# A change to a kernel

A Trainium2 kernel in raw Bass. Each change is traced through the code before it is run; then its result is given, and at the end why.

## The inputs

From the reference program:

~~~python
D_MODEL = 1024
BATCH = 1
SEQ = 512
DEPTH = 2
N_A = DEPTH // 2
N_B = DEPTH - N_A
N_VRES = max(N_A - 1, 0)
HEAD_DIM = 64
N_HEADS = D_MODEL // HEAD_DIM
D_FF = 4 * D_MODEL
DECAY_LORA = 64
AAA_LORA = 64
MV_LORA = 32
GATE_LORA = 160
Q_BLOCK = 128
N_MOD = 6
NORM_EPS = 1e-6
GN_EPS = 64e-5
L2_EPS = 1e-12
DEPTH_2 = 1
DN_HEADS = 8
DN_HEAD_DIM = 128
DN_WIDTH = DN_HEADS * DN_HEAD_DIM
CONV_K = 5
CHUNK = 64
MLA_HEADS = 8
Q_LORA = 512
KV_LORA = 256
NOPE_DIM = 128
ROPE_DIM = 64
V_DIM = 128
QK_DIM = NOPE_DIM + ROPE_DIM
MLA_WIDTH = MLA_HEADS * V_DIM
ROPE_THETA = 10000.0
N_EXPERTS = 16
CAPACITY_FACTOR = 2
D_EXPERT = 1024
N_BRANCHES = 2
EPS = 1e-6
IN_SPLITS = (3 * DN_WIDTH,
             DN_WIDTH,
             2 * DN_HEADS,
             2 * DN_HEADS,
             Q_LORA,
             KV_LORA,
             ROPE_DIM,
             N_BRANCHES * D_MODEL)
N_IN = sum(IN_SPLITS)
_drawn_inputs = setup_inputs
def setup_inputs(seed=0):
    out = dict(first_inputs(seed))
    for name, value in second_inputs(seed + 1).items():
        if name != "x":
            out[name + "_2"] = value
    return out
def setup_inputs(seed=0):
    import zlib
    import numpy as np
    out = dict(_drawn_inputs(seed))
    spreads = {}
    factors = {'rw_w1': 8.0,
     'rw_w2': 8.0,
     'rw_kk': 5.01,
     'rw_ka': 4.448,
     'rw_lnw': 4.926,
     'rw_lnb': 8.0,
     'kv_norm_g': 8.0,
     'kv_mod_b': 8.0,
     'kv_kg': 8.0,
     'fx_qg': 8.0,
     'final_g': 2.766,
     'b_mod_2': 3.941,
     'g_mix_2': 5.59,
     'a_log_2': 2.767,
     'dn_o_gain_2': 7.481,
     'q_gain_2': 8.0,
     'w_uq_2': 4.487,
     'kv_gain_2': 8.0,
     'g_ffn_2': 4.936}
    for name, (base, spread) in spreads.items():
        noise = np.random.default_rng([zlib.crc32(name.encode()), seed]).standard_normal(out[name].shape)
        drawn = base * np.exp(spread * noise) if base else spread * noise
        out[name] = __import__('jax').numpy.asarray(drawn.astype(out[name].dtype))
    for name, factor in factors.items():
        out[name] = (out[name] * factor).astype(out[name].dtype)
    return out
~~~

## The kernel

This version passes the check below. Parts that the changes do not touch are left out, as marked.

~~~python
import numpy as np
from contextlib import ExitStack
import concourse.bass as bass
from concourse import mybir
F32 = mybir.dt.float32
I32 = mybir.dt.int32
ALU = mybir.AluOpType
ACT = mybir.ActivationFunctionType
AX = mybir.AxisListType.X
P = 128
T = 512
D = 1024
KT = 8
EXPM05 = float(np.exp(-0.5))
MUL, ADD, SUB = ALU.mult, ALU.add, ALU.subtract
COPY, SQUARE, EXP, LN = ACT.Copy, ACT.Square, ACT.Exp, ACT.Ln
class Count:
    def __init__(self):
        self.n, self.at, self.known = 0, {}, False
# ... lines 20 to 27 left out
        self.at[key] = self.n
# ... lines 29 to 40 left out
class Engine:
    def __init__(self, e):
        self.e, self.passed = e, {}
    def wait_ge(self, sem, value):
        if value > self.passed.get(id(sem), 0):
            self.passed[id(sem)] = value
            self.e.wait_ge(sem, value)
    def tt(self, o, x, y, op):
        return self.e.tensor_tensor(o, x, y, op)
    def ts(self, o, x, s1, s2, op0, op1):
        return self.e.tensor_scalar(o, x, s1, s2, op0, op1) if op1 is not None else self.e.tensor_scalar(o, x, s1, None, op0)
    def stt(self, o, x, s, y, op0, op1, **kw):
        return self.e.scalar_tensor_tensor(out=o, in0=x, scalar=s, in1=y, op0=op0, op1=op1, **kw)
    def mm(self, o, l, r, start, stop):
        return self.e.matmul(o, l, r, start=start, stop=stop, skip_group_check=True)
    def tr(self, o, i, ident):
        return self.e.transpose(o, i, ident)
    def act(self, o, i, func, scale=1.0, bias=0.0, accum=None):
        if accum is not None:
            return self.e.activation(o, i, func, bias=bias, scale=scale, accum_out=accum)
        return self.e.activation(o, i, func, bias=bias, scale=scale)
# ... lines 62 to 102 left out
def consts():
    j = np.arange(128)[:, None]
    i = np.arange(128)[None, :]
    out = {"ident": (i == j), "incl": (j <= i), "ones": np.ones((128, 128)),
           "blk": (i // 64 == j // 64),
           "neg": np.where(i <= j, 0.0, -1e30)}
# ... lines 109 to 129 left out
    both = lambda lower, upper: np.where(up, upper, lower)
# ... lines 131 to 153 left out
        self.sems, self.at, self.first = sems, {}, first
# ... lines 155 to 161 left out
        before, self.held[k] = self.held[k], key
        self.count[k] += 16 * parts
        self.at[key] = (k, self.count[k])
# ... lines 165 to 169 left out
def program(nc, a, out):
    ctx = ExitStack()
    with ctx:
# ... lines 173 to 176 left out
        s_pe, s_dv, s_ac, s_gp = new_sem("pe_done"), new_sem("dve_done"), new_sem("act_done"), new_sem("pool_done")
        npe, ndv, nac, ngp = Count(), Count(), Count(), Count()
# ... lines 179 to 183 left out
        X = sb("X", 4096)
# ... lines 185 to 190 left out
        ARENA = 29248
        A = sb("A", ARENA)
# ... lines 193 to 229 left out
        def C(name, n=128):
            k = CON[name] * 128
            return con[:, k:k + n]
# ... lines 233 to 235 left out
        class Carve:
            def __init__(self, at=0):
                self.at = at
            def __call__(self, n):
                self.at += n
                assert self.at <= ARENA, self.at
                return A[:, self.at - n:self.at]
# ... lines 243 to 261 left out
        rowb, sqb, rstd, rowp = SM[:, 0:1024], SM[:, 1024:2048], SM[:, 2048:2560], A[:, 4096:4608]
        xtok = A[:, 0:4096].rearrange("p (t d) -> p t d", t=4)
# ... lines 264 to 267 left out
        def pe_start(pe):
            pe.wait_ge(s_in, 32)
            pe.wait_ge(s_x, 16)
            for k in range(KT):
                if k >= 4:
                    pe.wait_ge(s_ac, nac["x", k - 4])
                for t in range(4):
                    m = pe.tr(BK[k % 4][:, t * 128:t * 128 + 128], xtok[:, t, k * 128:k * 128 + 128], C("ident"))
# ... lines 276 to 297 left out
        def dv_mod_group(dv, key, g, cc, acc, before):
            for hf in range(2):
# ... lines 300 to 302 left out
                for j in range(4):
                    c = cact[:, cc + 4 * hf + j:cc + 4 * hf + j + 1]
                    if hf == 0 and j == 0:
                        if before:
                            dv.wait_ge(*before)
                        m = dv.ts(acc, v[:, j, :], c, None, MUL, None)
# ... lines 309 to 320 left out
        def dv_mod_end(dv, key, o, n, bias):
            dv.wait_ge(s_ac, nac["rowsum", key, n // 512 - 1])
            dv.tt(o, o, bias, ADD).then_inc(s_dv, ndv("mod", key))
# ... lines 324 to 329 left out
        def pe_mod(pe, key, n, bc, after, late=0):
            yield from idle(late)
            pe.wait_ge(*after)
            for g in range(n // 512):
# ... lines 334 to 338 left out
                for j in range(4):
                    m = pe.tr(BK[bc][:, 128 * j:128 * j + 128], mod_acc(g)[:, j * 128:(j + 1) * 128], C("ident"))
# ... lines 341 to 343 left out
        def ac_mod(ac, key, o, n, bc, late=0):
            yield from idle(late)
            for g in range(n // 512):
# ... lines 347 to 349 left out
                for j in range(4):
                    b = BK[bc][:, 128 * j:128 * j + 128]
                    m = ac.act(b, b, COPY, accum=o[:, 4 * g + j:4 * g + j + 1])
# ... lines 353 to 397 left out
        SQ8 = A[:, 16384:20480].rearrange("p (k t) -> p k t", k=8)
# ... lines 399 to 421 left out
        def ac_squares(ac, key, n, gain=None):
# ... lines 423 to 442 left out
        def pe_spin(pe, b, n):
            for _ in range(n):
                pe.tr(BK[b][:, 0:128], C("ident"), C("ident"))
        def ac_rstd(ac, key, b, eps=EPS):
            ac.wait_ge(s_pe, npe["ss", key])
            ac.act(rstd, BK[b][:, :], LN, scale=1.0 / D, bias=eps).then_inc(s_ac, nac())
            ac.wait_ge(s_ac, nac.n)
            ac.act(rstd, rstd, EXP, scale=-0.5).then_inc(s_ac, nac("rstd", key))
# ... lines 451 to 458 left out
        def ac_ss(ac, key, src, nk, o):
# ... lines 460 to 468 left out
            ac.act(o, o, EXP, scale=-0.5).then_inc(s_ac, nac("rstd", key))
        def dv_ss(dv, key, src, nk, o, inv_n, eps, b):
# ... lines 471 to 476 left out
            dv.ts(o, BK[b][:, :], inv_n, eps, MUL, ADD).then_inc(s_dv, ndv("var", key))
# ... lines 478 to 484 left out
        def ac_normed(ac, key, o3, gain, sh):
            for k in range(KT):
                ac.wait_ge(s_dv, ndv["nx", key, k])
                ac.act(o3[:, k, :], o3[:, k, :], ACT.Identity, scale=gain[:, k:k + 1], bias=sh[:, k:k + 1]).then_inc(s_ac, nac("nm", key, k))
        def dv_gain(dv, o, g, sc):
            dv.wait_ge(s_dv, ndv.n)
            dv.ts(o, sc, 1.0, None, ADD, None).then_inc(s_dv, ndv())
# ... lines 492 to 528 left out
        def dv_residual(dv, key, gate, n=KT):
# ... lines 530 to 560 left out
        def dv_mix(dv):
            for k in range(KT):
                dv.wait_ge(s_ac, nac["nm", "mix0", k])
                dv.tt(xx3[:, k, 1:T], h3[:, k, 0:T - 1], h3[:, k, 1:T], SUB).then_inc(s_dv, ndv())
                dv.ts(xx3[:, k, 0:1], h3[:, k, 0:1], -1.0, None, MUL, None).then_inc(s_dv, ndv("xx", k))
# ... lines 566 to 569 left out
            for i, (src, dst, j, c) in enumerate(((0, 0, 1, slice(0, 64)), (0, 0, 4, slice(64, 128)), (1, 1, 5, slice(0, 128)), (2, 2, 5, slice(0, 32)))):
                n = c.stop - c.start
                mu = col("rw_mu", 8 * j, 8).unsqueeze(2).broadcast_to([P, 8, n])
                dv.tt(low_mu[dst][:, :, c], w[src][:, :, c], mu, MUL).then_inc(s_dv, ndv("lm", i))
# ... lines 574 to 577 left out
            dv.ts(omka, col("rw_ka", 0, 8), -1.0, 1.0, MUL, ADD).then_inc(s_dv, ndv("mixed"))
# ... lines 579 to 610 left out
        def dv_mod0(dv, r):
            g, acc = 4 + r, M0[r % 2]
            for t in range(8):
# ... lines 614 to 618 left out
                if t == 0:
                    dv.wait_ge(*((s_pe, npe["row0", r - 2]) if r >= 2 else (s_dv, ndv["mixed"])))
                    m = dv.ts(acc, v, c, None, MUL, None)
# ... lines 622 to 746 left out
        def ac_prep(ac, ct):
# ... lines 748 to 757 left out
            ac.act(Lw, Lw, EXP, scale=-1.0).then_inc(s_ac, nac())
            n = nac.n
            ac.wait_ge(s_dv, ndv["za", ct])
            ac.act(Ab, Ab, EXP, scale=-1.0).then_inc(s_ac, nac())
            ac.wait_ge(s_ac, n)
            ac.act(Lw, Lw, LN, bias=1.0).then_inc(s_ac, nac())
            yield
            ac.wait_ge(s_ac, nac.n)
            ac.act(Lw, Lw, EXP, scale=-1.0).then_inc(s_ac, nac("lw", ct))
            ac.act(KKb, Kb, COPY, scale=col("rw_kk", ct)).then_inc(s_ac, nac("kk", ct))
            yield
            ac.act(Ab, Ab, LN, bias=1.0).then_inc(s_ac, nac())
            yield
            ac.wait_ge(s_ac, nac.n)
            ac.act(Ab, Ab, EXP, scale=-1.0).then_inc(s_ac, nac("ab", ct))
# ... lines 773 to 777 left out
            ac.act(Fs[ct % 3], c8(Lb)[:, :, 63], EXP, scale=-DECAY).then_inc(s_ac, nac("f", ct))
            ac.act(t1, t1, EXP, scale=DECAY).then_inc(s_ac, nac("e2", ct))
# ... lines 780 to 783 left out
            ac.act(t0, t0, EXP, scale=-0.5).then_inc(s_ac, nac("kinv", ct))
# ... lines 785 to 787 left out
            ac.act(t0, Lb, EXP, scale=-DECAY).then_inc(s_ac, nac("e1", ct))
            yield
            ac.wait_ge(s_ac, nac.n)
            ac.act(Lb, Lb, EXP, scale=DECAY).then_inc(s_ac, nac("e3", ct))
# ... lines 792 to 800 left out
        def dv_prep(dv, ct):
# ... lines 802 to 809 left out
            dv.ts(Lw, BK[2][:, :], col("rw_w0", ct), -40.0, ADD, ALU.max).then_inc(s_dv, ndv("zw", ct))
            dv.wait_ge(s_pe, npe["a2", ct])
            dv.ts(Ab, BK[3][:, :], col("rw_a0", ct), -40.0, ADD, ALU.max).then_inc(s_dv, ndv("za", ct))
# ... lines 813 to 820 left out
            dv.ts(t0, BK[3][:, :], 1e-24, None, ALU.max, None).then_inc(s_dv, ndv("kmax", ct))
# ... lines 822 to 827 left out
            dv.ts(Lw, Ab, col("rw_ka", ct), omka[:, ct:ct + 1], MUL, ADD).then_inc(s_dv, ndv())
# ... lines 829 to 960 left out
        def dv_scores(dv, ct):
# ... lines 962 to 977 left out
            dv.ts(XI, of16(AM)[:, :, 0:16], parity(0), None, MUL, None).then_inc(s_dv, ndv())
# ... lines 979 to 1113 left out
        def ac_post(ac, ct):
# ... lines 1115 to 1125 left out
            ac.act(t2, t2, EXP, scale=-0.5).then_inc(s_ac, nac("yr", ct))
            yield from idle(3)
            ac.wait_ge(s_dv, ndv["yn", ct])
            ac.act(Yb, Yb, ACT.Identity, scale=col("rw_lnw", ct), bias=col("rw_lnb", ct)).then_inc(s_ac, nac("yl", ct))
            yield from idle(11)
        def dv_post(dv, ct):
# ... lines 1132 to 1136 left out
            dv.ts(t2, BK[3][:, :], 1.0 / 64, 64e-5, MUL, ADD).then_inc(s_dv, ndv("yv", ct))
# ... lines 1138 to 1177 left out
        def dv_rwkv(dv):
# ... lines 1179 to 1187 left out
            dv.ts(g1, mod0[:, 16:24], 1.0, None, ADD, None).then_inc(s_dv, ndv("g1", "wo0"))
# ... lines 1189 to 1225 left out
        hid = kt(A[:, 0:16384], 32)
        lo, hi = slice(0, 256), slice(256, 512)
        hT2, hT3, hT1 = kt(A[:, 16384:20480], 16), kt(A[:, 20480:24576], 16), kt(H[:, :], 16)
        xT = [A[:, 20480 + 1024 * n:21504 + 1024 * n].rearrange("p (k t) -> p k t", k=4) for n in range(4)]
        SW = [[A[:, 24576 + 512 * n:25088 + 512 * n] for n in range(4)],
              [A[:, 26624 + 512 * n:27136 + 512 * n] for n in range(3)] + [rstd]]
        UA, VA = A[:, 28160:28416], A[:, 28416:28672]
# ... lines 1233 to 1306 left out
        def ac_mlp(ac, l, sh, *streams):
# ... lines 1308 to 1310 left out
            for n, s in enumerate((lo, hi)):
                ac.act(rstd[:, s], BK[7][:, s], LN, scale=1.0 / D, bias=EPS).then_inc(s_ac, nac())
                ac.wait_ge(s_ac, nac.n)
                ac.act(rstd[:, s], rstd[:, s], EXP, scale=-0.5).then_inc(s_ac, nac("rstd", key, n))
            for k in range(KT):
                ac.wait_ge(s_dv, ndv["nx", key, k])
                ac.act(h3[:, k, lo], h3[:, k, lo], ACT.Identity, scale=gs[:, k:k + 1], bias=sh[:, k:k + 1]).then_inc(s_ac, nac("nm", key, 0, k))
            for k in range(4):
                ac.wait_ge(s_gp, ngp["nx", key, k])
                ac.act(h3[:, k, hi], h3[:, k, hi], ACT.Identity, scale=gs[:, k:k + 1], bias=sh[:, k:k + 1]).then_inc(s_ac, nac("nm", key, 1, k))
# ... lines 1321 to 1354 left out
        def dv_sums(dv, l, i, S=SW):
# ... lines 1356 to 1368 left out
        def dv_unite(dv, l, g, i, j, far, gate=None, res=None, o3=hid, U=(UA, VA)):
# ... lines 1370 to 1415 left out
        def dv_mlp(dv, l, g, mod, *streams):
# ... lines 1417 to 1423 left out
            for k in range(4, 8):
                dv.wait_ge(s_gp, ngp["nx", key, k])
                dv.ts(h3[:, k, hi], h3[:, k, hi], gs[:, k:k + 1], mod[:, 24 + k:25 + k], MUL, ADD).then_inc(s_dv, ndv("nm", key, 1, k))
# ... lines 1427 to 1434 left out
            dv.ts(g1, mod[:, 40:48], 1.0, None, ADD, None).then_inc(s_dv, ndv("g1", "mlp" + l))
# ... lines 1436 to 1449 left out
            woven(both(), *streams)
        PROJ = ((1, 0, 4), (5, 0, 4), (2, 0, 3), (3, 0, 3), (2, 3, 4), (3, 3, 4), (6, 0, 4), (7, 0, 4), (4, 0, 4))
        def room(S, T, U):
            return ([[S[:, 2048 * n + 512 * m:2048 * n + 512 * m + 512] for m in range(4)] for n in range(2)],
                    [T[:, 1024 * n:1024 * n + 1024].rearrange("p (k t) -> p k t", k=4) for n in range(4)],
                    (U[:, 0:256], U[:, 256:512]))
        WO0_ROOM = room(A[:, 0:4096], A[:, 4096:8192], A[:, 8192:8704])
        def sp_sevens(sp, key, w, parts=range(4)):
            for i in parts:
                load(sp, ("mw", key, i), *[(1024 * n, (0, P), (8, 128), rows128(w[:, 512 * n + 128 * i:512 * n + 128 * i + 128])) for n in range(2)])
        def pe_sevens(pe, key, src3, there_, rm):
            S, T, _ = rm
            rhs = {1: src3[:, 0:4, lo], 2: src3[:, 4:8, lo], 3: src3[:, 4:8, hi], 4: T[3], 5: T[0], 6: T[1], 7: T[2]}
            for i in range(4):
                k, there = ring["mw", key, i]
                pe.wait_ge(ring.sems[k], there)
                for p, k0, k1 in PROJ if i == 0 else [(p, 0, 4) for p in SEVEN]:
                    if i:
                        pe.wait_ge(*((s_ac, nac["r1", key, i - 1]) if p == 1 else (s_dv, ndv["ev", key, i - 1, p])))
                    if p in (3, 5, 6, 7):
                        pe.wait_ge(*((s_gp, ngp["S", key, i]) if key == "wo0" and i < 2 else (s_dv, ndv["S", key, i])))
                        w = q4(S[i % 2][{5: 0, 6: 1, 7: 2, 3: 3}[p]])
                    else:
                        w = q4(quarter(key, i, {1: 0, 2: 1, 4: 3}[p]))
                    for kk in range(k0, k1):
                        if i == 0 and p <= 3:
                            there_(kk + (0 if p == 1 else 4))
                        elif i == 0:
                            pe.wait_ge(s_dv, ndv["T", key, p])
                        m = pe.mm(BK[BANK[p]][:, lo], w[:, kk, :], rhs[p][:, kk, :], kk == 0, kk == 3)
                    if k1 == 4:
                        if p == 4:
                            npe.mark_next("free", "mw", key, i)
                        m.then_inc(s_pe, npe("pr", key, i, p))
                    yield
        def ac_sevens(ac, key, rm, norm=None):
            for i in range(4):
                if i:
                    ac.wait_ge(s_dv, ndv["ua", key, i - 1])
                ac.wait_ge(s_pe, npe["pr", key, i, 1])
                ac.act(rm[2][0], BK[BANK[1]][:, lo], COPY).then_inc(s_ac, nac("r1", key, i))
                if i and norm:
                    ac_squares(ac, norm, 2 * i - 2)
                    ac_squares(ac, norm, 2 * i - 1)
            if norm:
                ac.ln_exp()
                ac_squares(ac, norm, 6)
                ac_squares(ac, norm, 7)
        def dv_near(dv, key, src3, rm):
            for k in (0, 2):
                m = dv.tt(rm[1][0][:, k:k + 2, :], src3[:, k:k + 2, hi], src3[:, k:k + 2, lo], SUB)
                m.then_inc(s_dv, ndv() if k == 0 else ndv("T", key, 5))
                yield
        def dv_far(dv, key, src3, rm):
            T = rm[1]
            b12, b21, b22 = src3[:, 0:4, hi], src3[:, 4:8, lo], src3[:, 4:8, hi]
            dv.wait_ge(s_dv, ndv["T", key, 5])
            dv.tt(T[1], b22, T[0], SUB).then_inc(s_dv, ndv("T", key, 6))
            dv.tt(T[2], b22, b12, SUB).then_inc(s_dv, ndv("T", key, 7))
            dv.wait_ge(s_dv, ndv["T", key, 6])
            dv.tt(T[3], b21, T[1], SUB).then_inc(s_dv, ndv("T", key, 4))
        def dv_sevens(dv, key, rm, **kw):
            for i in range(4):
                dv_unite(dv, key, i, i, i, 4, U=rm[2], **kw)
                if i < 2:
                    dv_sums(dv, key, i + 2, rm[0])
        cv = Carve()
        KZ, VV_, QZ = cv(8192), cv(4096), cv(8192)
        HQ = cv(4096)
        kz, qz = [v.rearrange("p (h t) -> p h t", h=16) for v in (KZ, QZ)]
        vt, hq3 = VV_.rearrange("p (t d) -> p t d", t=4), kt(HQ)
        gT = h3
        NF = cv(512)[0:16, :]
        LF, FA, FE = [cv(64) for _ in range(3)]
        nbs = [cv(512) for _ in range(2)]
        v3 = lambda v: v.rearrange("p (t h) -> p t h", t=4)
        lf3 = v3(LF)
        Eu = [HQ[:, 512 * n:512 * n + 512] for n in range(4)]
        PTu = [HQ[:, 2048 + 512 * n:2560 + 512 * n] for n in range(4)] + [cv(512) for _ in range(3)]
        SCB = [BK[b] for b in (5, 2, 0, 1)]
# ... lines 1530 to 1535 stand in the diff
            return v.unsqueeze(1).broadcast_to([P, 4, 16])
        def sp_tok(sp, key, w, n):
            for n0 in range(0, n, 512):
                for hf in range(2):
                    load(sp, ("tk", key, n0, hf), (0, (0, P), (4, 512), rows128(w[hf * 512:hf * 512 + 512, n0:n0 + 512])))
        def pe_tok(pe, key, src3, n, banks, emptied, between=None):
            i = 0
            for n0 in range(0, n, 512):
                sl = [ring["tk", key, n0, hf] for hf in range(2)]
                for t in range(4):
                    if i >= len(banks):
                        pe.wait_ge(*emptied(i - len(banks)))
                    for k in range(8):
                        s, there = sl[k // 4]
                        pe.wait_ge(ring.sems[s], there)
                        if i == 0 and k == 4 and between:
                            between()
                        m = pe.mm(BK[banks[t % len(banks)]][:, :], src3[:, k, t * 128:t * 128 + 128], wv(s, 0, (0, P), (4, 512))[:, k % 4, :], k == 0, k == 7)
                    if t == 3:
                        npe.mark_next("free", "tk", key, n0, 0)
                        npe.mark_next("free", "tk", key, n0, 1)
                    m.then_inc(s_pe, npe("tk", key, i))
                    i += 1
                    yield
        def sp_small(sp, key, w, n):
            load(sp, ("sm", key), (0, (0, P), (8, n), rows128(w)))
        def pe_small(pe, key, n, b):
            k, there = ring["sm", key]
            pe.wait_ge(ring.sems[k], there)
            v = wv(k, 0, (0, P), (8, n))
            for t in range(4):
                for kk in range(8):
                    m = pe.mm(BK[b][:, t * n:t * n + n], h3[:, kk, t * 128:t * 128 + 128], v[:, kk, :], kk == 0, kk == 7)
            npe.mark_next("free", "sm", key)
            m.then_inc(s_pe, npe("sm", key))
        def pe_headnorm(pe, key, j):
            pe.wait_ge(s_ac, nac["hsq", key, j])
            pe.mm(BK[3][:, :], C("blk"), nbs[j % 2], True, True).then_inc(s_pe, npe("hss", key, j))
        def pe_headproj(pe, key, src3, normed, last=True):
            j = 0
            for _ in pe_proj(pe, key, src3, KT, D, (0, 1, 2), lambda j: (s_dv, ndv["hn", key, j]), normed=normed):
                if j:
                    pe_headnorm(pe, key, j - 1)
                j += 1
            if last:
                pe_headnorm(pe, key, 7)
        def ac_headproj(ac, key):
            for j in range(9):
                if j:
                    nb = nbs[(j - 1) % 2]
                    ac.wait_ge(s_pe, npe["hss", key, j - 1])
                    ac.act(nb, BK[3][:, :], LN, scale=1.0 / 64, bias=EPS).then_inc(s_ac, nac())
                    ac.wait_ge(s_ac, nac.n)
                    ac.act(nb, nb, EXP, scale=-0.5).then_inc(s_ac, nac("hr", key, j - 1))
                if j < 8:
                    ac.wait_ge(s_pe, npe["pj", key, j])
                    if j >= 2:
                        ac.wait_ge(s_dv, ndv["hn", key, j - 2])
                    ac.act(nbs[j % 2], BK[j % 3][:, :], SQUARE).then_inc(s_ac, nac("hsq", key, j))
        def dv_headproj(dv, key, dst, gain):
            for j in range(8):
                dv.wait_ge(s_ac, nac["hr", key, j])
                for i, h in enumerate(half):
                    m = dv.stt(dst[h, 2 * j + i, :], BK[j % 3][h, :], gain[h, :], nbs[j % 2][h, :], MUL, MUL)
                    m.then_inc(s_dv, ndv() if i == 0 else ndv("hn", key, j))
        UNITS = [(ct, u) for ct in range(8) for u in (((0, 3, 0),), ((1, 3, 0),), ((0, 2, 0), (0, 0, 384)), ((1, 2, 0), (1, 0, 384)), ((0, 1, 0), (1, 1, 256)))]
        NU = len(UNITS)
        def sp_fox(sp):
            run(sp_proj(sp, "k", a["kv_w"][:, 0:1024], KT, D))
            sp_tok(sp, "v", a["kv_w"][:, 1024:2048], D)
            sp_small(sp, "f", a["kv_w"][:, 2048:2064], 16)
            sp_sevens(sp, "og", a["fx_wqg"][:, 1024:2048])
            run(sp_proj(sp, "q", a["fx_wqg"][:, 0:1024], KT, D))
            sp.wait_ge(s_ac, nac["nf"])
            sp.wait_ge(s_gp, ngp["kz"])
            for hd in range(16):
                r = 64 - 64 * (hd % 2)
                sp.dma(kz[r:r + 1, hd, :], NF[hd:hd + 1, :]).then_inc(s_gate, 16)
            sp_sevens(sp, "wo1", a["fx_wo"])
        def pe_fox(pe):
            pe.wait_ge(s_dv, ndv["ev", "0", 19, 7])
            pe_squares(pe, "kv", 7)
            pe_spin(pe, 6, 18)
            pe_headproj(pe, "k", h3, "kv", last=False)
            run(pe_tok(pe, "v", h3, D, (4, 5, 6, 7), lambda i: (s_ac, nac["v1", i]), lambda: pe_headnorm(pe, "k", 7)))
            pe.wait_ge(s_ac, nac["v1", 6])
            pe_small(pe, "f", 16, 6)
            pe.wait_ge(s_ac, nac["v1", 7])
            pe.wait_ge(s_dv, ndv["hn", "k", 7])
            for j, _ in enumerate(pe_sevens(pe, "og", hq3, lambda k: pe.wait_ge(s_ac, nac["nm", "mix1", k]), OG_ROOM)):
                if j == 12:
                    pe.wait_ge(s_dv, ndv["lf"])
                    for i in range(4):
                        m = pe.mm(BK[6][0:16, 128 * i:128 * i + 128], lf3[:, i, :], C("incl"), i == 0, True)
                        if i < 3:
                            pe.mm(BK[6][0:16, 128 * i + 128:512], lf3[:, i, :], C("ones", 1).broadcast_to([P, 384 - 128 * i]), i == 0, False)
                    m.then_inc(s_pe, npe("F"))
            pe.wait_ge(s_dv, ndv["res", "og", 7])
            pe_headproj(pe, "q", hq3, "mix1", last=False)
            pe.wait_ge(s_dv, ndv["hn", "k", 7])
            pe.wait_ge(s_gp, ngp["qz"])
            pe.wait_ge(s_gate, 256)
            for n in range(-3, NU + 2):
                if n + 3 < NU:
                    pe_score(pe, n + 3)
                if n == -3:
                    pe_headnorm(pe, "q", 7)
                if 0 <= n < NU:
                    pe_weights(pe, n)
                if n == NU:
                    joined = pe_sevens(pe, "wo1", gT, lambda k: pe.wait_ge(s_dv, ndv["o1", k]), WO1_ROOM)
                    next(joined)
                if n >= 2 and n % 5 == 1:
                    pe_values(pe, n // 5 - 1)
            run(joined)
        def pe_score(pe, n):
            ct, subs = UNITS[n]
# ... lines 1653 to 1663 stand in the diff
            b = BK[3 + n % 2]
            pe.wait_ge(s_dv, ndv["dg", n, "u"])
            if n >= 2:
                pe.wait_ge(s_ac, nac["pu", n - 2])
            for h, qt, o in subs:
                for k in range(qt + 1):
                    c = slice(o + 128 * k, o + 128 * k + 128)
                    m = pe.tr(b[:, c], Eu[n % 4][:, c], C("ident"))
            m.then_inc(s_pe, npe("tu", n))
        def pe_values(pe, ct):
            if ct >= 2:
                pe.wait_ge(s_dv, ndv["o1", ct - 2])
            pe.wait_ge(s_ac, nac["pu", 5 * ct + 4])
            turned = [(PTu[n % 7], s) for n in range(5 * ct, 5 * ct + 5) for s in UNITS[n][1]]
            for q in range(4):
                for k in range(q + 1):
                    for pt, (h, qt, o) in turned:
                        if qt == q:
                            hd = 2 * ct + h
                            m = pe.mm(BK[6 + ct % 2][half[h], qt * 128:qt * 128 + 128], vt[:, k, hd * 64:hd * 64 + 64],
                                      pt[:, o + 128 * k:o + 128 * k + 128], k == 0, k == qt)
            m.then_inc(s_pe, npe("ou", ct))
        def ac_fox(ac, sh):
            ac_norm(ac, "kv", modk[:, 0:8])
            ac_normed(ac, "mix1", hq3, gsq, sh)
            ac_headproj(ac, "k")
            for i in range(8):
                ac.wait_ge(s_pe, npe["tk", "v", i])
                ac.act(vt[:, i % 4, i // 4 * 512:i // 4 * 512 + 512], BK[4 + i % 4][:, :], COPY).then_inc(s_ac, nac("v1", i))
            ac.wait_ge(s_dv, ndv["fa"])
            ac.act(FE, FA, ACT.Abs).then_inc(s_ac, nac())
            ac.wait_ge(s_ac, nac.n)
            ac.act(FE, FE, EXP, scale=-1.0).then_inc(s_ac, nac())
            ac.wait_ge(s_ac, nac.n)
            ac.act(FE, FE, LN, bias=1.0).then_inc(s_ac, nac("fe"))
            ac_sevens(ac, "og", OG_ROOM)
            ac.wait_ge(s_pe, npe["F"])
            ac.act(NF, BK[6][0:16, :], COPY, scale=-1.0).then_inc(s_ac, nac("nf"))
            for j in range(4):
                for t in (j, j + 4):
                    ac.wait_ge(s_dv, ndv["res", "og", t])
                    ac.act(gT[:, t, :], gT[:, t, :], ACT.Sigmoid).then_inc(s_ac, nac("og", t))
            ac.ln_exp()
            ac_headproj(ac, "q")
            for n in range(-3, NU):
                if n + 3 < NU:
                    ac_exp(ac, n + 3)
                if n >= 0:
                    ac.wait_ge(s_pe, npe["tu", n])
                    if n >= 7:
                        ac.wait_ge(s_pe, npe["ou", (n - 7) // 5])
                    ac.act(PTu[n % 7], BK[3 + n % 2][:, :], COPY).then_inc(s_ac, nac("pu", n))
        def ac_exp(ac, n):
            ct, subs = UNITS[n]
            if n >= 4:
                ac.wait_ge(s_pe, npe["tu", n - 4])
# ... lines 1720 to 1726 stand in the diff
            dv_gain(dv, gsq, col("norm_mix_g1", 0, 8), mod1[:, 8:16])
            for k in range(KT):
                dv.tt(hq3[:, k, :], x3[:, k, :], rstd, MUL).then_inc(s_dv, ndv("nx", "mix1", k))
            dv.ts(qgain, col("fx_qg"), 0.125, None, MUL, None).then_inc(s_dv, ndv())
            dv_headproj(dv, "k", kz, col("kv_kg"))
            dv.wait_ge(s_ac, nac["nm", "mix1", 7])
            run(dv_near(dv, "og", hq3, OG_ROOM))
            dv_far(dv, "og", hq3, OG_ROOM)
            dv_sums(dv, "og", 0, OG_ROOM[0])
            dv_sums(dv, "og", 1, OG_ROOM[0])
            dv.wait_ge(s_pe, npe["sm", "f"])
            dv.tt(v3(FA), v3(BK[6][:, 0:64]), bc4(col("kv_fb", 0, 16)), ADD).then_inc(s_dv, ndv("fa"))
            dv.wait_ge(s_ac, nac["fe"])
            dv.wait_ge(s_dv, ndv.n)
            dv.ts(FA, FA, 0.0, None, ALU.min, None).then_inc(s_dv, ndv())
            dv.wait_ge(s_dv, ndv.n)
            dv.tt(LF, FA, FE, SUB).then_inc(s_dv, ndv("lf"))
            dv_sevens(dv, "og", OG_ROOM, o3=gT, res="og")
            dv_headproj(dv, "q", qz, qgain)
            def ahead():
                yield from idle(25)
                dv.wait_ge(s_pe, npe["su", 19])
                for i in range(2):
                    dv_sums(dv, "wo1", i, WO1_ROOM[0])
                    yield from idle(3)
                dv.wait_ge(s_dv, ndv["o1", 3])
                yield from dv_near(dv, "wo1", gT, WO1_ROOM)
            first = ahead()
            for n in range(-3, NU + 3):
                if n + 3 < NU:
                    dv_max(dv, n + 3)
                if 0 <= n + 2 < NU:
                    dv_diagonal(dv, n + 2)
                next(first, None)
                if n >= 3 and (n - 3) % 5 == 4:
                    ct = (n - 3) // 5
                    dv.wait_ge(s_pe, npe["ou", ct])
                    dv.tt(gT[:, ct, :], BK[6 + ct % 2][:, :], gT[:, ct, :], MUL).then_inc(s_dv, ndv("o1", ct))
            dv.wait_ge(s_dv, ndv["o1", 7])
            dv_far(dv, "wo1", gT, WO1_ROOM)
            dv.ts(g1, mod1[:, 16:24], 1.0, None, ADD, None).then_inc(s_dv, ndv("g1", "wo1"))
            dv.wait_ge(s_dv, ndv.n)
            dv_sevens(dv, "wo1", WO1_ROOM, gate=g1, res="wo1")
        def dv_max(dv, n):
            ct, subs = UNITS[n]
# ... lines 1772 to 1786 stand in the diff
                m = dv.ts(e, e, s[:, 4 * i + 2:4 * i + 3], None, MUL, None)
                m.then_inc(s_dv, ndv("dg", n, "u") if i == len(subs) - 1 else ndv())
        def gp_fox(gp):
            gp_squares(gp, "kv")
            gp.wait_ge(s_pe, npe["pr", "0", 31, 4])
            gp.wait_ge(s_gp, ngp.n)
            for i, h in enumerate((half[1], half[0])):
# ... lines 1794 to 1799 stand in the diff
                m.then_inc(s_gp, ngp() if i == 0 else ngp("qz"))
                gp.wait_ge(s_gp, ngp.n)
        cv = Carve()
        OD = cv(4096)
        od3 = kt(OD)
        step8 = lambda v: v.rearrange("p (s h) -> p s h", s=8)
        BE, GG2, GCs, EG, NEG, EKS, BEK, TA, TB = [step8(cv(64)) for _ in range(9)]
        EGL = [step8(cv(64)) for _ in range(2)]
        win = a["w_in_2"]
        ea = mods[:, 185:201]
        QKs = [pair8(cv(1024)) for _ in range(3)]
        DNRs = [pair8(cv(1024)) for _ in range(2)]
        tok8 = lambda v: v.rearrange("p (s d) -> p s d", s=8)
        VTs, KTs, OOs = [[tok8(cv(1024)) for _ in range(2)] for _ in range(3)]
        DTTs = [c8(cv(512)) for _ in range(2)]
        DTM, DAM = cv(512), cv(512)
        DT, DA = c8(DTM), c8(DAM)
        DXI, DXTMP = DTM[:, 0:256].rearrange("p (i c) -> p i c", i=16), DTM[:, 256:320]
        EB = pair8(cv(1024))
        E_, DG_ = c8(cv(512)), c8(cv(512))
        O_, OQ = cv(512), cv(512)
        RWs = [[cv(512) for _ in range(3)] for _ in range(2)]
        SSs = [[cv(128) for _ in range(2)] for _ in range(2)]
        XS2, U2s = cv(128), [cv(128) for _ in range(2)]
        PB = SM[:, 0:516]
        geps, EPS2 = mods[:, 176:184], mods[:, 222:223]
        R1_, V2_, SQG = A[:, 25600:26112], A[:, 26112:26624], A[:, 28672:29184]
        ggs = mods[:, 209:217]
        cw = col("conv_w_2", 0, 120).rearrange("p (c j) -> p c j", c=24)
        def dcon(name, off=0, rows=slice(0, P)):
            k = CON[name] * 128 + off
            return con[rows, k:k + 64]
        def dover8(name, off=0):
            return dcon(name, off).unsqueeze(1).broadcast_to([P, 8, 64])
        def chunk_of(n, s):
            return 7 - s if n else s
        def sp_gates(sp):
            sp_small(sp, "ba", win[:, 4096:4128], 32)
        def pe_gates(pe):
            pe.wait_ge(s_dv, ndv["ev", "1", 19, 7])
            pe_squares(pe, "final1", 7)
            pe_spin(pe, 6, 18)
        def pe_ba(pe):
            k, there = ring["sm", "ba"]
            pe.wait_ge(ring.sems[k], there)
            v = wv(k, 0, (0, P), (8, 32)).rearrange("p k (i r h) -> p k i r h", i=2, r=2)
            ba = BK[4][:, 0:128].rearrange("p (s i h) -> p s i h", s=8, i=2)
            for s in range(8):
                for kk in range(8):
                    for n, h in enumerate(half):
                        c = chunk_of(n, s)
                        m = pe.mm(ba[h, s, :, :], h3[:, kk, c * 64:c * 64 + 64], v[:, kk, :, n, :], kk == 0, kk == 7)
            npe.mark_next("free", "sm", "ba")
            m.then_inc(s_pe, npe("sm", "ba"))
        def pe_gates2(pe):
            pe.wait_ge(s_dv, ndv["gg"])
            of_half = [C("iota")[:, n:n + 1].broadcast_to([P, 128]) for n in (66, 67)]
            for n, c in enumerate((C("d_incl"), C("blk"), *of_half)):
                m = pe.mm(BK[5][:, 64 * n:64 * n + 64], c, GG2, True, True)
            m.then_inc(s_pe, npe("gc"))
        def ac_gates(ac):
            ac.act(geps, col("final_g", 0, 8), SQUARE).then_inc(s_ac, nac())
            ac.wait_ge(s_ac, nac.n)
            ac.act(geps, geps, LN, bias=EPS).then_inc(s_ac, nac())
            ac.wait_ge(s_ac, nac.n)
            ac.act(geps, geps, EXP, scale=0.5).then_inc(s_ac, nac())
            ac.wait_ge(s_ac, nac.n)
            for k in range(KT):
                if k == 6:
                    ac.ln_exp()
                ac_squares(ac, "final1", k, geps)
            ac_rstd(ac, "final1", 7, EPS2)
            for k in range(KT):
                ac.wait_ge(s_dv, ndv["nx", "mix2", k])
                ac.act(h3[:, k, :], h3[:, k, :], ACT.Identity, bias=mod2[:, k:k + 1]).then_inc(s_ac, nac("nm", "mix2", k))
            ac.act(ea, col("a_log_2", 0, 16), EXP).then_inc(s_ac, nac("ea"))
        def ac_gates2(ac):
            ba = BK[4][:, 0:128].rearrange("p (s i h) -> p s i h", s=8, i=2)
            yield from idle(10)
            ac.wait_ge(s_dv, ndv["ta"])
            ac.act(TB, TA, ACT.Abs).then_inc(s_ac, nac())
            ac.wait_ge(s_ac, nac.n)
            ac.act(TB, TB, EXP, scale=-1.0).then_inc(s_ac, nac())
            ac.wait_ge(s_ac, nac.n)
            ac.act(TB, TB, LN, bias=1.0).then_inc(s_ac, nac("tb"))
# ... lines 1885 to 1888 left out
            for n in range(2):
                ac.act(EGL[n], gc[:, 2 + n, :, :], EXP).then_inc(s_ac, nac() if n == 0 else nac("egl"))
            ac.wait_ge(s_dv, ndv["eks"])
            ac.act(EKS, EKS, EXP).then_inc(s_ac, nac("eks"))
            ac.wait_ge(s_ac, nac["gcs"])
            ac.act(EG, GCs, EXP).then_inc(s_ac, nac("eg"))
# ... lines 1895 to 1904 left out
        def dv_gates2(dv):
# ... lines 1906 to 1921 left out
            dv.ts(NEG, EG, -1.0, None, MUL, None).then_inc(s_dv, ndv())
# ... lines 1923 to 1938 left out
        def gp_xnormed(gp, hd):
            yield from idle(20)
            for k in {5: (0, 1, 2), 6: (3, 4, 5), 7: (6, 7)}.get(hd, ()):
# ... lines 1942 to 1944 left out
                gp.ts(x3[:, k, :], x3[:, k, :], col("final_g", k), None, MUL, None).then_inc(s_gp, ngp("xf", k))
# ... lines 1946 to 1990 left out
        def dv_dfetch(dv, hd):
# ... lines 1992 to 1994 left out
            for i in range(3):
# ... lines 1996 to 2001 left out
                dv.ts(RW[i], PB[:, 0:512], cw[:, 8 * i + hd, 0:1], None, MUL, None).then_inc(s_dv, ndv())
# ... lines 2003 to 2041 left out
        def ac_dprep(ac, hd):
# ... lines 2043 to 2062 left out
            ac.act(E_, E_, EXP).then_inc(s_ac, nac("de", hd))
# ... lines 2064 to 2067 left out
            for i in (1, 0):
                ac.wait_ge(s_ac, nac["dln", hd, i])
                ac.act(RW[i], RW[i], EXP, scale=-0.5).then_inc(s_ac, nac("dr", hd, i))
            yield from idle(21)
        def dv_dprep(dv, hd):
# ... lines 2073 to 2082 left out
            dv.ts(RW[1], BK[4][:, :], 1e-6, None, ADD, None).then_inc(s_dv, ndv("dvar", hd, 1))
            yield
            dv.wait_ge(s_pe, npe["dss", hd, 0])
            dv.ts(RW[0], BK[3][:, :], 1e-6, None, ADD, None).then_inc(s_dv, ndv("dvar", hd, 0))
# ... lines 2087 to 2093 left out
        def pe_dscores(pe, hd, left):
# ... lines 2095 to 2102 left out
            def turn(src, b, q):
                for j in range(4):
                    for n, h in enumerate(half):
                        m = pe.mm(BK[b][h, 128 * j:128 * j + 128], src[:, chunk_of(n, 4 * q + j), :], C("ident"), True, True)
# ... lines 2107 to 2178 left out
        def dv_dscores(dv, hd):
# ... lines 2180 to 2191 left out
            for n in range(2):
                dv.wait_ge(s_dv, ndv.n)
                for h, i in zip(half, ("p i c -> p i c", "p c i -> p i c")):
                    raw = of16(DAM)[h, :, 16 * n:16 * n + 16].rearrange(i)
                    m = dv.stt(DXI[h, :, :], raw, parity(1, h), DXI[h, :, :], MUL, ADD) if n else dv.ts(DXI[h, :, :], raw, parity(0, h), None, MUL, None)
# ... lines 2197 to 2349 left out
        def ac_dpost(ac, hd):
# ... lines 2351 to 2364 left out
            ac.act(OQ, OQ, EXP, scale=-0.5).then_inc(s_ac, nac("dor", hd))
            yield from idle(12)
            if hd == 4:
                ac.wait_ge(s_pe, npe["ssx"])
                ac.ln_exp()
                ac.act(R1_, BK[0][:, :], LN, scale=1.0 / D, bias=EPS).then_inc(s_ac, nac())
                ac.wait_ge(s_ac, nac.n)
                ac.act(R1_, R1_, EXP, scale=-0.5).then_inc(s_ac, nac("r1"))
            yield from idle(12)
        def dv_dpost(dv, hd):
# ... lines 2375 to 2379 left out
            dv.ts(OQ, BK[2][:, :], 1.0 / 128, 1e-6, MUL, ADD).then_inc(s_dv, ndv("dov", hd))
# ... lines 2381 to 2390 left out
        GDR = [A[:, k:k + 512] for k in (26624, 27136, 27648, 28160, 21184, 21696, 22208, 22720)]
# ... lines 2392 to 2446 left out
        cv.at = 16064
        CK, KR, CO, SI, R0, R1 = cv(1024), cv(512), cv(512), cv(512), cv(512), cv(512)
        ck3 = kt(CK, 2)
        WOUT_ROOM = room(H, A[:, 0:4096], A[:, 8192:8704])
        cv.at = 21184
# ... lines 2452 to 2515 left out
        def ac_mla(ac):
# ... lines 2517 to 2536 left out
            for key, src, nk, g, r, b in LATS:
                ac.wait_ge(s_pe, npe["lss", key])
                ac.act(r, BK[b][:, :], LN, scale=1.0 / (128 * nk), bias=EPS).then_inc(s_ac, nac("lln", key))
            for key, src, nk, g, r, b in LATS:
                ac.wait_ge(s_ac, nac["lln", key])
                ac.act(r, r, EXP, scale=-0.5).then_inc(s_ac, nac("lr", key))
# ... lines 2543 to 2546 left out
        def dv_mla(dv):
# ... lines 2548 to 2550 left out
            dv.ts(ang, ang, C("iota")[:, 64:65], None, MUL, None).then_inc(s_dv, ndv())
            dv.wait_ge(s_dv, ndv.n)
            dv.ts(n_, ang, float(1 / (2 * np.pi)), MAGIC, MUL, ADD).then_inc(s_dv, ndv())
            dv.wait_ge(s_dv, ndv.n)
            dv.ts(n_, n_, -MAGIC, None, ADD, None).then_inc(s_dv, ndv())
# ... lines 2556 to 2559 left out
            dv.ts(ang, ang, 3.1415925, -3.1415925, ALU.min, ALU.max).then_inc(s_dv, ndv("ang"))
# ... lines 2561 to 2563 left out
            dv.ts(CO, CO, -2.0, 1.0, MUL, ADD).then_inc(s_dv, ndv("co"))
# ... lines 2565 to 2703 left out
        def pe_heads(pe):
            run(pe_latin(pe, 0))
            pe_lscores(pe, 0)
            for n in range(16):
# ... lines 2708 to 2712 left out
                for e in range(2):
# ... lines 2714 to 2716 left out
                    for k in range(4):
                        s = slice(k * 128, k * 128 + 128)
                        m = pe.tr(BK[2 + e][:, s], LE[e][:, s], C("ident"))
# ... lines 2720 to 2736 left out
        def ac_lexp(ac, n):
            for e in range(2):
# ... lines 2739 to 2743 left out
                ac.act(LE[e], BK[e][:, :], EXP, scale=192 ** -0.5, bias=lsm[e][:, 1:2], accum=lsm[e][:, 2:3]).then_inc(s_ac, nac("le", n, e))
# ... lines 2745 to 2768 left out
        def dv_lmax(dv, n):
            for e in range(2):
                dv.wait_ge(s_pe, npe["ls", n, e])
                dv.e.tensor_reduce(lsm[e][:, 1:2], BK[e][:, :], AX, ALU.max, negate=True).then_inc(s_dv, ndv())
                dv.wait_ge(s_dv, ndv.n)
                dv.ts(lsm[e][:, 1:2], lsm[e][:, 1:2], 192 ** -0.5, None, MUL, None).then_inc(s_dv, ndv("lmx", n, e))
            for e in range(2):
                dv.wait_ge(s_ac, nac["le", n, e])
                dv.e.reciprocal(lsm[e][:, 3:4], lsm[e][:, 2:3]).then_inc(s_dv, ndv())
                dv.wait_ge(s_dv, ndv.n)
                dv.ts(LE[e], LE[e], lsm[e][:, 3:4], None, MUL, None).then_inc(s_dv, ndv("ldg", n, e))
# ... lines 2780 to 2797 left out
        more.extend(A[:, ARENA - 2048 * (MORE - n):ARENA - 2048 * (MORE - n - 1)] for n in range(MORE))
# ... lines 2799 to 2821 left out
        def ac_rstd_tok(ac, key, b):
            ac.wait_ge(s_pe, npe["vt", key])
            ac.act(RR[:, 4:8], BK[b][:, 0:4], LN, scale=1.0 / D, bias=EPS).then_inc(s_ac, nac("lv", key))
            ac.wait_ge(s_ac, nac["lv", key])
            ac.act(RR[:, 8:12], RR[:, 4:8], EXP, scale=-0.5).then_inc(s_ac, nac("rt", key))
# ... lines 2827 to 2859 left out
        def pe_wout(pe):
# ... lines 2861 to 2869 left out
            for j, _ in enumerate(pe_sevens(pe, "wout", me3, lambda n: pe.wait_ge(s_gp, ngp["me", n]), WOUT_ROOM)):
                if j == 4:
                    pe.wait_ge(s_dv, ndv["rc"])
                    pe.mm(BK[6][:, 0:16], RR[0:16, 12:13].broadcast_to([16, 128]), C("ident")[0:16, 0:16], True, True).then_inc(s_pe, npe("cl"))
# ... lines 2874 to 2879 left out
        def dv_wr(dv):
            k, there = ring["sm", "router"]
            dv.ts(gs, mod2[:, 32:40], 1.0, None, ADD, None).then_inc(s_dv, ndv())
# ... lines 2883 to 2914 left out
        def pe_moe(pe):
            pe_var_tok(pe, "ffn", 7, range(1, 2))
            def by_tokens(k):
# ... lines 2918 to 2920 left out
                for t in range(4):
                    m = pe.tr(BK[4 + k % 2][:, t * 128:t * 128 + 128], x3[:, k, t * 128:t * 128 + 128], C("ident"))
# ... lines 2923 to 2926 left out
            for t in range(4):
                m = pe.tr(BK[1][0:16, t * 128:t * 128 + 128], v3(AF)[:, t, :], C("ident"))
# ... lines 2929 to 2932 left out
            for n, v in enumerate((SMb, WKb)):
                pe.wait_ge(s_dv, ndv["chosen" if n == 0 else "rk16"])
                for t in range(4):
                    m = pe.tr(BK[2 + n][:, 16 * t:16 * t + 16], v[:, t * 128:t * 128 + 128], C("ident")[0:16, 0:16])
# ... lines 2937 to 2964 left out
            def turn(pr, banks):
# ... lines 2966 to 2970 left out
                for hf in range(2):
                    for f in range(4):
                        m = pe.tr(BK[banks[hf]][:, f * 128:f * 128 + 128], HI.rearrange("p (g q j) -> p g j q", g=4, j=2)[:, 2 * hf + f // 2, f % 2, :], C("ident"))
# ... lines 2974 to 2991 left out
            def spread(pr):
# ... lines 2993 to 2995 left out
                for t in range(4):
                    m = pe.tr(BK[6][:, t * 128:t * 128 + 128], SWp[pr % 2][:, t * 128:t * 128 + 128], C("ident"))
# ... lines 2998 to 3006 left out
            def by_token(k, ts):
                pe.wait_ge(s_gp, ngp["gd"])
                pe.wait_ge(s_dv, ndv["cmb", 7, k])
                for t in ts:
# ... lines 3011 to 3054 left out
        def ac_moe(ac):
# ... lines 3056 to 3065 left out
            ac.act(AF, AF, EXP).then_inc(s_ac, nac("af"))
# ... lines 3067 to 3073 left out
            def gathered(pr):
                ac.wait_ge(s_gain, 160)
                for q in range(2):
                    ac.wait_ge(s_pe, npe["xe", pr, q])
                    for k in range(4 * q, 4 * q + 4):
                        m = ac.act(XEp[pr % 2][:, k, :], BK[4 + q][:, k % 4 * 128:k % 4 * 128 + 128], ACT.Identity, scale=GSP[:, k:k + 1], bias=SHP[:, k:k + 1])
# ... lines 3080 to 3122 left out
        def dv_moe(dv):
# ... lines 3124 to 3131 left out
            dv.e.tensor_reduce(s4[:, 0:4], af3, AX, ALU.max).then_inc(s_dv, ndv())
# ... lines 3133 to 3135 left out
            dv.e.tensor_reduce(s4[:, 4:8], af3, AX, ADD).then_inc(s_dv, ndv())
            dv.wait_ge(s_dv, ndv.n)
            dv.e.reciprocal(s4[:, 4:8], s4[:, 4:8]).then_inc(s_dv, ndv())
# ... lines 3139 to 3147 left out
            dv.ts(SMb, WKb, 0.0, None, ALU.is_lt, None).then_inc(s_dv, ndv("chosen"))
# ... lines 3149 to 3187 left out
            for t in range(4):
                dv.wait_ge(s_pe, npe["out", max(t, 1)])
                dv.ts(ot[:, t, 512:1024], BK[4 + t][:, :], RR[:, 8 + t:9 + t], None, MUL, None).then_inc(s_dv, ndv("out", t))
        def gp_moe(gp):
            gp_squares(gp, "ffn")
            gp.wait_ge(s_pe, npe["rt"])
            for k in range(KT):
                gp.ts(gd3[:, k, :], C("ident"), col("g_final_2", k), None, MUL, None).then_inc(s_gp, ngp() if k < 7 else ngp("gd"))
# ... lines 3196 to 3335 left out
~~~

## The check

Each version is built for the chip and then run in the instruction-level simulator with its race detector on. The run must end, and the outputs must be finite and agree with the reference within bounds. A version can fail by a data race, a semaphore race, a deadlock, NaN or inf, wrong values, a read of memory that it has not written, or a refusal by the build. The simulator fills memory that was never written with NaN and refuses most reads of bytes that still belong to an earlier tile.

## Change 1, to the kernel above

~~~diff
--- before.py
+++ after.py
@@ -1530,6 +1530,7 @@
         smu = [cv(8) for _ in range(4)]
         qgain, gsq = mods[:, 184:185], mods[:, 209:217]
         UF = A[:, 28160:28672]
+        LATER = A[:, 28672:29184]
         assert cv.at <= 28160
         OG_ROOM, WO1_ROOM = room(QZ[:, 0:4096], QZ[:, 4096:8192], UF), room(KZ[:, 0:4096], QZ[:, 0:4096], UF)
         def bc4(v):
@@ -1653,11 +1654,10 @@
             b = SCB[n % 4]
             pe.wait_ge(s_dv, ndv["hn", "q", max(ct, min(n + 4, 7) if n else 0)])
             if n >= 4:
-                pe.wait_ge(s_ac, nac["eu", n - 4])
+                pe.wait_ge(s_dv, ndv["mu", n - 4, len(UNITS[n - 4][1]) - 1])
             for h, qt, o in subs:
                 hd, w = 2 * ct + h, 128 * qt + 128
-                pe.mm(b[:, o:o + w], qz[:, hd, qt * 128:qt * 128 + 128], kz[:, hd, 0:w], True, False)
-                m = pe.mm(b[:, o + w - 128:o + w], C("ident"), C("neg"), False, True)
+                m = pe.mm(b[:, o:o + w], qz[:, hd, qt * 128:qt * 128 + 128], kz[:, hd, 0:w], True, True)
             m.then_inc(s_pe, npe("su", n))
         def pe_weights(pe, n):
             ct, subs = UNITS[n]
@@ -1720,7 +1720,7 @@
             ac.wait_ge(s_dv, ndv["mu", n, len(subs) - 1])
             for i, (h, qt, o) in enumerate(subs):
                 w = 128 * qt + 128
-                m = ac.act(Eu[n % 4][:, o:o + w], SCB[n % 4][:, o:o + w], EXP, bias=smu[n % 4][:, 4 * i:4 * i + 1], accum=smu[n % 4][:, 4 * i + 1:4 * i + 2])
+                m = ac.act(Eu[n % 4][:, o:o + w], Eu[n % 4][:, o:o + w], EXP, scale=-1.0, bias=smu[n % 4][:, 4 * i:4 * i + 1], accum=smu[n % 4][:, 4 * i + 1:4 * i + 2])
                 m.then_inc(s_ac, nac("eu", n) if i == len(subs) - 1 else nac())
         def dv_fox(dv):
             dv_norm(dv, "kv", col("kv_norm_g", 0, 8), modk[:, 8:16])
@@ -1772,15 +1772,19 @@
             dv.wait_ge(s_pe, npe["su", n])
             if n >= 4:
                 dv.wait_ge(s_dv, ndv["dg", n - 4, "u"])
+                dv.wait_ge(s_pe, npe["tu", n - 4])
+            dv.wait_ge(s_gp, ngp["later"])
             for i, (h, qt, o) in enumerate(subs):
-                m = dv.e.tensor_reduce(smu[n % 4][:, 4 * i:4 * i + 1], SCB[n % 4][:, o:o + 128 * qt + 128], AX, ALU.max, negate=True)
+                w = 128 * qt + 128
+                m = dv.e.tensor_tensor_reduce(out=Eu[n % 4][:, o:o + w], in0=SCB[n % 4][:, o:o + w], in1=LATER[:, 512 - w:512], scale=-1.0, scalar=3.0e38,
+                                              op0=ADD, op1=ALU.min, accum_out=smu[n % 4][:, 4 * i:4 * i + 1])
                 m.then_inc(s_dv, ndv("mu", n, i))
         def dv_diagonal(dv, n):
             ct, subs = UNITS[n]
             s = smu[n % 4]
             dv.wait_ge(s_ac, nac["eu", n])
-            for i in range(len(subs)):
-                dv.e.reciprocal(s[:, 4 * i + 2:4 * i + 3], s[:, 4 * i + 1:4 * i + 2]).then_inc(s_dv, ndv())
+            w = 4 * len(subs) - 3
+            dv.e.reciprocal(s[:, 2:2 + w:4], s[:, 1:1 + w:4]).then_inc(s_dv, ndv())
             dv.wait_ge(s_dv, ndv.n)
             for i, (h, qt, o) in enumerate(subs):
                 e = Eu[n % 4][:, o:o + 128 * qt + 128]
@@ -1794,6 +1798,10 @@
                 m = gp.e.memset(kz[h, i:16:2, :], 0.0)
                 m.then_inc(s_gp, ngp() if i == 0 else ngp("kz"))
                 gp.wait_ge(s_gp, ngp.n)
+            gp.e.memset(LATER[:, 0:384], 0.0).then_inc(s_gp, ngp())
+            gp.wait_ge(s_gp, ngp.n)
+            gp.ts(LATER[:, 384:512], C("neg"), 1.0, None, MUL, None).then_inc(s_gp, ngp("later"))
+            gp.wait_ge(s_gp, ngp.n)
             gp.wait_ge(s_pe, npe["pr", "og", 3, 4])
             for i, h in enumerate((half[1], half[0])):
                 m = gp.e.memset(qz[h, i:16:2, :], 1.0)
~~~

### Trace

1. Hunks in order.
 - Line 1530: new view `LATER = A[:, 28672:29184]`, 512 columns of the arena.
 - `pe_score`: the reuse wait on `SCB[n % 4]` moves from `nac["eu", n-4]` to the last `ndv["mu", n-4, ...]`. The mask matmul goes, and the score matmul gets `True, True`.
 - `ac_exp`: input moves from PSUM to `Eu[n % 4]` in place, with `scale=-1.0`.
 - `dv_max`: two new waits (`npe["tu", n-4]` and `ngp["later"]`). `tensor_reduce` becomes `tensor_tensor_reduce`, which writes `Eu` and `smu` column `4*i`.
 - `dv_diagonal`: one strided reciprocal replaces a loop of them.
 - `gp_fox`: memset of LATER 0:384, scaled copy of `C("neg")` into 384:512, key `"later"`.

2. Space of LATER. `ARENA = 29248`, so 29184 fits. The fox carve is KZ, VV_, QZ, HQ 24576; NF 25088; LF, FA, FE 25280; nbs 26304; three PTu 27840; smu 27872. That is under `assert cv.at <= 28160`. UF ends at 28672, where LATER starts, so no printed fox buffer overlaps.

3. Does another phase hold those columns? In the MLP, `SW[1]` ends at 28160 and UA, VA end at 28672. `SQG = A[:, 28672:29184]` belongs to the later delta-net phase, and the expert phase uses `more` slots. The printed part of the dn carve, summed from `cv = Carve()`, ends at 25152. The location behind `mod_acc` and the users of SQG are left out. The Pool write sits after `gp.wait_ge(s_pe, npe["pr", "0", 31, 4])`, a late product of MLP "0", which orders earlier PE reads, since the Trainium skill (TensorE page) has matmuls complete in program order. No conflict is shown; some risk remains in the hidden lines.

4. Who writes LATER before its first read? `gp.e.memset(LATER[:, 0:384], 0.0)` and `gp.ts(LATER[:, 384:512], C("neg"), 1.0, ...)` cover all 512 columns. Each increments through `ngp` and is followed by `gp.wait_ge(s_gp, ngp.n)`, so `"later"` implies the memset too. `dv.wait_ge(s_gp, ngp["later"])` precedes the first read. Both are SBUF operations, legal on Pool. The Pool stream reaches `"later"` before its wait on `npe["pr", "og", 3, 4]`, so nothing in fox holds it up in a cycle.

5. Is the mask oriented and aligned as before? `"neg": np.where(i <= j, 0.0, -1e30)` has j on the partition. The old matmul with `C("ident")` as stationary produced exactly that matrix on columns `o+w-128:o+w`. Now `LATER[:, 512-w:512]` has its last 128 columns as neg. w=512 takes 0:512; w=384 takes 128:512; w=256 takes 256:512; w=128 takes 384:512. The mask lands on the diagonal block in every case.

6. Arithmetic. Taking the operation as (in0 + in1) times scale, then a min from 3.0e38, Eu = -(score+mask) and smu column 0 = min(-score) = -max. A masked element is about +1e30, below 3e38, and the diagonal is always allowed, so the min is finite. ACT forms `exp(-1.0 * Eu + smu)` = exp(score - max), with masked terms exp(-1e30) = 0. This equals the old `EXP, bias=smu` on the raw score. The accumulator still gives the row sum in column `4*i+1`. Whether scale precedes the reduction is the builder's definition, and the keyword choices (-1, min) fit only that reading.

7. Operand legality. in0 is PSUM and in1 is SBUF; the Trainium skill's PSUM page allows one PSUM tensor input per VectorE instruction. All start at partition 0 and are fp32. The output is SBUF.

8. Score matmul flags. For unit 2 the subs are (0,2,0) and (0,0,384) in one bank. The second matmul's start clears has_written bits for the bank but not data, by the PSUM page. Neither region is accumulated afterwards, so both stay intact. The old first matmul needed a follow-up with start False; that follow-up is gone.

9. Bank reuse. `SCB` is now read only by DVE, as ACT reads Eu. `pe_score(4)` waits for `mu,0,0`; `pe_score(6)` waits for `mu,2,1`, the second sub; the last, `pe_score(39)`, waits for `mu,35,0`, since unit 35 is `((0,3,0),)`. Each is the final DVE read of that bank. For n<4 the waits on `ndv["hn","q",...]` are untouched. `wo1` products begin after `pe_weights(39)`, which waits `dg,39,u`, hence eu and mu. No bank conflict.

10. First writes to Eu by DVE instead of ACT. `Eu[0] = HQ[:, 0:512]` is `hq3[:,0,:]`, still the moving source of `pe_headproj(pe, "q", hq3, ...)`. Can dv_max(0) overwrite it early? `dv.wait_ge(s_pe, npe["su", 0])` comes first, and score 0 is issued after all q projections, which finish in program order. Closed. The same holds for n=1..3.

11. Reuse of Eu for n>=4. The earlier readers and writers are DVE `tensor_tensor_reduce` n-4, ACT exp n-4, DVE scaling n-4 and PE transposes `tu n-4`. `dg,n-4,u` covers the first three, because `dv_diagonal` waits eu and the exp waits mu; the new `npe["tu", n-4]` covers PE. ACT's read of new Eu is after `dv["mu", n, len(subs)-1]`, which covers both subs. `smu` column 0 is read by exp n-4, already behind dg n-4.

12. Does the tu wait close a cycle? DVE iteration n runs dv_max(n+3), needing tu n-1. PE issues that in its iteration n-1 after score(n+2), which needs mu n-2 (DVE iteration n-5). `pe_weights(n-1)` needs dg n-1 (DVE iteration n-3) and pu n-3. ACT gives pu n-3 after ac_exp(n), needing mu n (DVE iteration n-3), and after `ou (n-10)//5`, issued by PE no later than iteration n-4. Middle trip n=7: dv_max(10) needs tu 6; weights 6 need dg 6 (DVE iteration 4) and pu 4, which needs exp 7 and so mu 7 (DVE iteration 4). All earlier.

13. Values path. In PE iteration 6, after weights 6, `pe_values(0)` waits pu 4, satisfied as above; DVE at n=7 then waits ou 0, after dv_max(10). `o1 ct-2` lies several iterations back. `ahead()` waits su 19 around DVE iteration 22, when PE is past score 19, and `o1,3` comes in DVE iteration 22, before its wait near iteration 28 to 30. Last trip: dv_max(39) at n=36 needs tu 35, fed by dg 35 from n=33. No deadlock.

14. Reciprocal. One sub: w=1, slices 2:3:4 and 1:2:4, one column. Two subs: w=5, slices 2:7:4 = columns 2, 6 and 1:6:4 = columns 1, 5, inside `cv(8)`. The scaling reads `4*i+2`: 2 and 6. The following `dv.wait_ge(s_dv, ndv.n)` covers the single increment; `dg` keys are unchanged.

15. Weighing. The riskiest new access is the DVE write into `Eu[n % 4]`, closed by `dv.wait_ge(s_pe, npe["tu", n - 4])` and, at the start, by `su`. What stays open is the unseen tenant of columns 28672:29184 around this phase and the builder's reading of `tensor_tensor_reduce`. Nothing printed fails, so the forecast is a pass.

Verdict before the run: it passes the check (chance of passing: 83 in 100).

### Result

The version passed the check. It also gave the right result on a Trainium2 chip.

## Why change 1 passed

A near version failed with a data race:

~~~text
RaceCondition: Serialization hazard (Pool instruction with Q7 core 4 writing SBUF partitions 64-79 then Pool instruction with Q7 core 0 writing SBUF partitions 64-79): the earlier instruction is Pool instruction #117 and engine Pool is only synchronized with Pool instructions through #115 when the current instruction issues; two Q7 cores both reading, or both writing, the same 16 SBUF partitions at the same time can corrupt data and hang the Pool engine (seen on trn2 hardware). Make the Pool engine wait for the earlier instruction's completion before it issues the current one.
Earlier instruction:
[cut]
~~~

From that version to this one:

~~~diff
--- before.py
+++ after.py
@@ -1800,5 +1800,7 @@
                 gp.wait_ge(s_gp, ngp.n)
             gp.e.memset(LATER[:, 0:384], 0.0).then_inc(s_gp, ngp())
+            gp.wait_ge(s_gp, ngp.n)
             gp.ts(LATER[:, 384:512], C("neg"), 1.0, None, MUL, None).then_inc(s_gp, ngp("later"))
+            gp.wait_ge(s_gp, ngp.n)
             gp.wait_ge(s_pe, npe["pr", "og", 3, 4])
             for i, h in enumerate((half[1], half[0])):
~~~

The softmax itself holds because the first write of `Eu` waits on `su` and, from n = 4, on `npe["tu", n - 4]`. The place where it could most easily have broken is the Pool sequence in `gp_fox`. The memset of `LATER[:, 0:384]` starts at partition 0. It is followed by `gp.ts(LATER[:, 384:512], ...)`, also at partition 0, and then by memsets of `qz[h, i:16:2, :]`, taken first over `half[1]`.

The message states the rule: Q7 cores 4 and 0 both wrote partitions 64-79, with no wait between the two Pool instructions. The Q7 cores are counted from the operand's start partition: an operand starting at partition 0 gives 64-79 to core 4, while one starting at partition 64 gives them to core 0. Different columns do not help, since the rule goes by partitions.

The near version lacks both `gp.wait_ge(s_gp, ngp.n)` lines around the `gp.ts`. The wait on `npe["pr", "og", 3, 4]` is on PE and does not make Pool wait for its own instruction. The earlier instruction is likely the `gp.ts` and the later one the first `qz` memset, which the second added wait separates; the message names the earlier one only as #117, with Pool synchronized through #115, which fits the `LATER` memset as #116 and the `gp.ts` as #117. The first added wait separates two operands that both start at partition 0.

The trace in hindsight. The forecast was right. Steps 10 to 12 decided the DVE, PE and ACT side: su, tu and dg cover each reuse of `Eu`, and no cycle forms. Step 4 quoted the wait after the memset and after the copy, but used them only to show that `"later"` implies the memset; it never asked which Q7 core owns which partitions when the next Pool operand starts at `half[1]`, so the real Pool hazard was not examined. Step 3 rested on left-out lines about columns 28672 to 29184, and step 6 on a guess at the order of scale and reduction in `tensor_tensor_reduce`; the pass and the right result on the chip settle both doubts for this version.

To carry over. When a change adds Pool instructions beside others whose operands start at a different partition, check for a wait on Pool's own semaphore between them, even where their columns are disjoint.
